# A change to a kernel

A Trainium2 kernel in raw Bass. Each change is traced through the code before it is run; then its result is given, and at the end why.

## The inputs

From the reference program:

~~~python
D_MODEL = 1024
BATCH = 1
SEQ = 512
DEPTH = 1
HEAD_DIM = 64
N_HEADS = 8
N_KV_HEADS = 2
GROUP = N_HEADS // N_KV_HEADS
WINDOW = 128
BLOCK = 128
ATTN_SCALE = HEAD_DIM ** -0.5
ATTN_WIDTH = N_HEADS * HEAD_DIM
KV_WIDTH = N_KV_HEADS * HEAD_DIM
CONV_GROUPS = 8
CONV_WIDTH = CONV_GROUPS * 64
CONV_K = 3
IN_WIDTH = ATTN_WIDTH + 2 * KV_WIDTH + 3 * CONV_WIDTH + 2 * D_MODEL
D_FF = 2816
FFN_CONV_K = 3
NORM_EPS = 1e-5
DEPTH_2 = 2
CHUNK = 64
MIX_WIDTH = D_MODEL
ATT_HEADS = 8
ATT_HEAD_DIM = 64
ATT_WIDTH = ATT_HEADS * ATT_HEAD_DIM
LEFT_CHUNKS = 8
BAND = (LEFT_CHUNKS + 1) * CHUNK
REL_CLIP = 256
RET_HEADS = 4
RET_HEAD_DIM = 128
RET_WIDTH = RET_HEADS * RET_HEAD_DIM
SPLIT_WIDTHS = (ATT_WIDTH, ATT_WIDTH, ATT_WIDTH, ATT_WIDTH,
                RET_WIDTH, RET_WIDTH, RET_WIDTH, RET_WIDTH)
IN_WIDTH_2 = sum(SPLIT_WIDTHS)
EPS = 1e-6
ROPE_BASE = 10000.0
NEG_INF = -1e30
_drawn_inputs = setup_inputs
def setup_inputs(seed=0):
    out = dict(first_inputs(seed))
    for name, value in second_inputs(seed + 1).items():
        if name != "x":
            out[name + "_2"] = value
    return out
def setup_inputs(seed=0):
    import zlib
    import numpy as np
    out = dict(_drawn_inputs(seed))
    spreads = {}
    factors = {'sinks': 7.599, 'ffn_norm': 2.922, 'rel_bias_2': 8.0, 'final_gain_2': 2.867}
    for name, (base, spread) in spreads.items():
        noise = np.random.default_rng([zlib.crc32(name.encode()), seed]).standard_normal(out[name].shape)
        drawn = base * np.exp(spread * noise) if base else spread * noise
        out[name] = __import__('jax').numpy.asarray(drawn.astype(out[name].dtype))
    for name, factor in factors.items():
        out[name] = (out[name] * factor).astype(out[name].dtype)
    return out
~~~

## The kernel

This version passes the check below. Parts that the changes do not touch are left out, as marked.

~~~python
from contextlib import ExitStack
import numpy as np
import concourse.bass as bass
from concourse import mybir
F32 = mybir.dt.float32
F32R = mybir.dt.float32r
I32 = mybir.dt.int32
ALU = mybir.AluOpType
ACT = mybir.ActivationFunctionType
P = 128
SEQ = 512
NB = SEQ // P
D = 1024
KT = D // P
# ... lines 15 to 19 left out
EPS1, EPS2 = 1e-5, 1e-6
RET_HEADS, RET_DIM = 4, 128
FF_PASSES = FT // 2
IN1, BRANCH, OUT1, UP, DOWN = 0, 34, 42, 50, 94
IN2, OUT2, LAYER_UNITS = 116, 148, 40
# ... lines 25 to 31 stand in the diff
ATT1 = 20
C_MIX, C_BIN, C_FFN, C_FIN, C_GAIN, C_FGAIN, C_CONV = 0, 8, 42, 50, 58, 74, 82
N_COLS = 94
THREE_FIRST, THREE_UNITS = 8, 15
def main_bank(u):
    layer_unit = (u - IN2) % LAYER_UNITS
    if u >= IN2 and THREE_FIRST <= layer_unit < THREE_FIRST + THREE_UNITS:
# ... lines 39 to 42 left out
def emptied(u):
    return u + 1 if u < DOWN else u - IN2 + DOWN + 8 + 1
# ... lines 45 to 57 left out
def two_pi_parts(scale):
    rest, parts = 2 * np.pi * scale, []
# ... lines 60 to 69 left out
):
# ... lines 71 to 81 left out
    ident = keep("ident", [P, P], F32)
# ... lines 83 to 86 left out
    raw = keep("raw", [P, 2, 8, 256], F32)
    w_hi = keep("w_hi", [P, 4, 8, P], F32R)
    w_lo = keep("w_lo", [P, 4, 8, P], F32R)
    h = keep("h", [P, KT, SEQ], F32)
    x_hi = keep("x_hi", [P, KT, SEQ], F32R)
    x_lo = keep("x_lo", [P, KT, SEQ], F32R)
# ... lines 93 to 110 left out
    r_tok = keep("r_tok", [P, 2, NB], F32)
    unused = keep("unused", [P, 1], F32)
    region = (placed[0] + K - 1) // K * K
    def at(name, shape, dt, kb):
        size = int(np.prod(shape[1:])) * 4
        end = region + int(kb * K) + size
        assert end <= 229344, (name, end - 229344)
        return nc.alloc_sbuf_tensor_at(name, shape, dt, offset=region + int(kb * K))
# ... lines 119 to 133 left out
    q1 = at("q1", [P, 4, SEQ], F32, 64)
# ... lines 135 to 137 left out
    v_raw = at("v_raw", [P, SEQ], F32, 82)
# ... lines 139 to 143 left out
    g_hi = at("g_hi", [P, FT, SEQ], F32R, 0)
    g_lo = at("g_lo", [P, FT, SEQ], F32R, 44)
    up_in = at("up_in", [P, 2, SEQ + 2], F32, 88)
    gate_y = at("gate_y", [P, 2, SEQ], F32, 92.0625)
# ... lines 148 to 154 stand in the diff
    rv = at("rv", [P, NB, SEQ], F32, 44)
    rel = at("rel", [P, 8, SEQ], F32, 52)
    decay = at("decay", [P, RET_HEADS, SEQ], F32, 68)
    cos_t = at("cos_t", [P, SEQ], F32, 92)
# ... lines 159 to 162 left out
    swapped = at("swapped", [P, SEQ], F32, 78)
# ... lines 164 to 173 left out
    main = [nc.alloc_psum_tensor(f"main{i}", [P, SEQ], F32) for i in range(4)]
    aux = [nc.alloc_psum_tensor(f"aux{i}", [P, SEQ], F32) for i in range(4)]
# ... lines 176 to 183 left out
    def sem(name):
        return nc.alloc_semaphore(name)
# ... lines 186 to 188 left out
    raw_loaded = [sem("raw_loaded0"), sem("raw_loaded1")]
# ... lines 190 to 194 left out
    hi_ready = sem("hi_ready")
    lo_ready = sem("lo_ready")
    unit_done = sem("unit_done")
    bank_empty = sem("bank_empty")
# ... lines 199 to 205 left out
    x_ready = sem("x_ready")
# ... lines 207 to 210 left out
    norm_inverted = sem("norm_inverted")
    root_ready = sem("root_ready")
    diagonal_ready = sem("diagonal_ready")
    factor_spread = sem("factor_spread")
    factor_ready = sem("factor_ready")
    decay_loaded = sem("decay_loaded")
# ... lines 217 to 222 stand in the diff
    conv_ready = sem("conv_ready")
    scored = sem("scored")
    peaked = sem("peaked")
    peak_ready = sem("peak_ready")
# ... lines 227 to 231 left out
    mixed_read = sem("mixed_read")
# ... lines 233 to 246 left out
    rotated = sem("rotated")
# ... lines 248 to 250 left out
    ret_read = sem("ret_read")
# ... lines 252 to 286 left out
    def snapped(engine, values):
        return [v if isinstance(v, int) else engine.snap(v) for v in values]
    def pass_taps(j, i):
        return taps[:].rearrange("p (j g i c) -> p j g i c", j=3, g=2, c=2)[:, j, :, bass.ds(i, 1), :]\
# ... lines 291 to 296 stand in the diff
        return i // NB, i % NB
    block_cm = nc.Block()
    block = block_cm.__enter__()
    @block.sync
    def _(sp):
        def panel(n, first, second):
            if n >= 2:
                sp.wait_ge(lo_ready, 2 * n - 2)
            load(n % 2, first, second)
        def load(slot, first, second):
            sp.dma_start(raw[:, slot, 0:4, :], first).then_inc(raw_loaded[slot], 16)
            sp.dma_start(raw[:, slot, 4:8, :], second).then_inc(raw_loaded[slot], 16)
        def projection(n, w, c0):
            panel(n, tile_rows(w, 0, 4, c0, 256), tile_rows(w, 4, 4, c0, 256))
        def x_chunk(c):
            sp.dma_start(x_rows[:, :, 256 * c:256 * c + 256],
                         x[0, :, 256 * c:256 * c + 256].rearrange("(b p) d -> p b d", p=P))\
                .then_inc(x_loaded[c], 16)
        def small_loads():
            rows = lambda v: v.rearrange("(t p) -> t p", p=P)
            sp.dma_start(vec_rows[C_BIN:C_FFN, :], rows(b_in[0])).then_inc(vec_loaded, 16)
            sp.dma_start(vec_rows[C_FFN:C_FIN, :], rows(ffn_norm[0])).then_inc(vec_loaded, 16)
            sp.dma_start(vec_rows[C_FIN:C_GAIN, :], rows(final_norm)).then_inc(vec_loaded, 16)
            sp.dma_start(vec_rows[C_GAIN:C_FGAIN, :],
                          norm_gain_2.rearrange("l (t p) -> (l t) p", p=P)).then_inc(vec_loaded, 16)
            sp.dma_start(vec_rows[C_FGAIN:C_CONV, :], rows(final_gain_2)).then_inc(vec_loaded, 16)
# ... lines 323 to 326 left out
            sp.dma_start(sink_cols[:], sinks.to_broadcast((P, 8))).then_inc(vec_loaded, 16)
            sp.dma_start(bias_rows[:], rel_bias_2.rearrange("l h r -> (l h) r")).then_inc(bias_loaded, 16)
# ... lines 329 to 331 left out
        for i in range(17):
# ... lines 333 to 338 left out
            if i == 6:
                sp.wait_ge(band_ready, 1)
                sp.dma_start(band_rows, band[:]).then_inc(band_stored, 16)
        for i in range(4):
            panel(BRANCH // 2 + i, tile_rows(w_attn_branch[0], 0, 4, 256 * i, 256),
                  tile_rows(w_conv_branch[0], 0, 4, 256 * i, 256))
        for i in range(4):
            projection(OUT1 // 2 + i, w_out[0], 256 * i)
        with sp.Fori(0, FF_PASSES) as i:
            counts = snapped(sp, [4 * i + UP - 2, 4 * i + UP])
            columns = snapped(sp, [256 * i, 256 * i + D_FF])
            for part in range(2):
                halves = [w_up[0][512 * j:512 * j + 512, bass.ds(columns[part], 256)]
                          .rearrange("(k p) c -> p k c", p=P) for j in range(2)]
                sp.wait_ge(lo_ready, counts[part])
                load((UP // 2 + part) % 2, *halves)
        for i in range(11):
            pair = []
            for j in (2 * i, 2 * i + 1):
                half, k = j // 11, 2 * (j % 11)
                rows = tile_rows(w_down[0], k, 2, 512 * half, 512)
                pair.append(rows.rearrange("p k (c n) -> p k c n", c=2))
            n = DOWN // 2 + i
            sp.wait_ge(lo_ready, 2 * n - 2)
            for j in range(2):
# ... lines 364 to 373 stand in the diff
            sp.wait_ge(out_ready, b + 1)
            sp.dma_start(out[0, b * P:(b + 1) * P, :], out_rows[:, b, :]).then_inc(out_stored, 16)
        sp.wait_ge(out_stored, 16 * NB)
    @block.tensor
    def _(pe):
        def products(u, bank, rows, right_hi, right_lo, first, last, waits=None):
            for j, r in enumerate(rows):
                if waits:
                    waits(j)
                hi, lo = w_hi[:, u % 4, r, :], w_lo[:, u % 4, r, :]
                pe.matmul(bank, hi, right_hi[j], start=first and j == 0, stop=False)
                pe.matmul(bank, hi, right_lo[j], start=False, stop=False)
                done = pe.matmul(bank, lo, right_hi[j], start=False, stop=last and j == len(rows) - 1)
            return done
        def operands_wait(u):
            pe.wait_ge(lo_ready, u + 1)
            if u >= 4:
                pe.wait_ge(bank_empty, emptied(last_use(u)))
        def project(u, phase, order=tuple(range(KT)), middle=None, hi=x_hi, lo=x_lo, ready=x_ready,
                    wait=False):
            operands_wait(u)
            bank = main[main_bank(u)][:]
            def tile_wait(j):
                if wait:
                    pe.wait_ge(ready, KT * phase + j + 1)
            for part in range(2):
                some = order[4 * part:4 * part + 4]
                done = products(u, bank, some, [hi[:, k, :] for k in some], [lo[:, k, :] for k in some],
                                part == 0, part == 1, lambda j, part=part: tile_wait(4 * part + j))
                if part == 0 and middle:
                    middle()
            done.then_inc(unit_done, 1)
        def sum_tokens(column, *squared):
            for b in range(NB):
                for j, tile in enumerate(squared):
                    done = pe.matmul(aux[3][:, column + b:column + b + 1], tile[:, b * P:(b + 1) * P],
                                     mean[:, 0:1], start=j == 0, stop=j == len(squared) - 1)
            return done
        def sum_norm(count, norms=1):
            pe.wait_ge(sq_added, count)
            if norms == 2:
                pe.wait_ge(final_added, KT)
            for which in range(norms):
                done = sum_tokens(NB * which, sum_sq[:, which, :])
            done.then_inc(norm_summed, 1)
# ... lines 419 to 422 left out
                             start=False, stop=True)
        def spread_factor(index):
            pe.wait_ge(diagonal_ready, index + 1)
# ... lines 426 to 434 stand in the diff
            if i >= 1:
                pe.wait_ge(mixed_read, i)
            for j, kb in enumerate(blocks):
                for half in range(2):
                    rows = slice(64 * half, 64 * half + 64)
                    done = pe.matmul(aux[3][rows, 0:P], value(kb, half),
                                     turned[:, half, j * P:(j + 1) * P],
                                     start=j == 0, stop=j == len(blocks) - 1)
            done.then_inc(mixed, 1)
        def turn(i, n, soft):
            if i >= 1:
                pe.wait_ge(turned_ready, i)
            for half in range(2):
                pe.wait_ge(probs_ready, 2 * i + half + 1)
                for j in range(n):
                    done = pe.transpose(turned_block(n, half, j),
                                        soft(i, half, n * P)[:, j * P:(j + 1) * P], ident[:])
                done.then_inc(probs_turned, 1)
# ... lines 453 to 468 left out
        pe.transpose(aux[3][:, 0:KT], vec_rows[0:KT, :], ident[0:KT, 0:KT]).then_inc(vec_turned, 1)
        def turn_x(k):
# ... lines 471 to 475 left out
            for b in range(NB):
                done = pe.transpose(aux[k % 4][:, b * P:(b + 1) * P], x_rows[:, b, k * P:(k + 1) * P],
                                    ident[:])
            done.then_inc(x_turned, 1)
        turn_x(0)
        turn_x(1)
        for k in range(KT):
            if k + 2 < KT:
                turn_x(k + 2)
            if k == 6:
# ... lines 486 to 488 left out
                for a in range(2):
                    done = pe.transpose(aux[0][:, 128 + 66 * a:194 + 66 * a], tap_rows[:, a, :],
                                        ident[0:66, 0:66])
                done.then_inc(vec_turned, 1)
            pe.wait_ge(x_ready, k + 1)
            for u in range(2):
                if k == 0:
                    pe.wait_ge(lo_ready, u + 1)
                done = products(u, main[u][:], [k], [x_hi[:, k, :]], [x_lo[:, k, :]], k == 0, k == KT - 1)
                if k == KT - 1:
                    done.then_inc(unit_done, 1)
        blocks1 = lambda s: [b for b in (s % NB - 1, s % NB) if b >= 0]
        query1 = lambda s: q1[:, s // NB, (s % NB) * P:(s % NB + 1) * P]
# ... lines 502 to 505 left out
        for u in range(IN1 + 2, BRANCH):
            if u == ATT1:
                pe.wait_ge(v_ready, 1)
            attends = ATT1 <= u < ATT1 + 10
            project(u, 0, middle=(lambda u=u: slot1(first_slot(u))) if attends
                    else (lambda: sum_norm(KT)) if u == 2 else None)
            if attends:
                slot1(first_slot(u) + 1)
            if u == 2:
# ... lines 515 to 521 stand in the diff
                pe.wait_ge(attn_ready, 4)
                pe.wait_ge(conv_ready, 4)
                pe.wait_ge(mixed_read, 16)
            products(u, main[u % 4][:], range(4), [attn_hi[:, k, :] for k in range(4)],
                     [attn_lo[:, k, :] for k in range(4)], True, True)
            products(u, aux[u % 4][:], range(4, 8), [conv_hi[:, k, :] for k in range(4)],
                     [conv_lo[:, k, :] for k in range(4)], True, True).then_inc(unit_done, 1)
        for u in range(OUT1, UP):
            project(u, 0, hi=merged_hi, lo=merged_lo, ready=merged_ready, wait=u == OUT1)
        for u in range(UP, UP + 4):
            project(u, 1, wait=u == UP)
            if u == UP:
                sum_norm(2 * KT)
            if u == UP + 1:
                spread_factor(1)
        with pe.Fori(1, FF_PASSES) as i:
            weights = snapped(pe, [4 * i + UP + part + 1 for part in range(4)])
            banks = snapped(pe, [4 * i + UP + part - 3 for part in range(4)])
            for part in range(4):
                u = UP + part
                pe.wait_ge(lo_ready, weights[part])
                pe.wait_ge(bank_empty, banks[part])
                products(u, main[u % 4][:], range(KT), [x_hi[:, k, :] for k in range(KT)],
                         [x_lo[:, k, :] for k in range(KT)], True, True).then_inc(unit_done, 1)
        for u in range(DOWN, IN2):
            panel, c = divmod(u - DOWN, 2)
            pe.wait_ge(lo_ready, u + 1)
            for j in (2 * panel, 2 * panel + 1):
                half, k = j // 11, 2 * (j % 11)
                if half == 1 and k == 0 and c == 0:
                    pe.wait_ge(bank_empty, emptied(DOWN - 1))
                pe.wait_ge(g_ready, k + 2)
                for ch in range(2):
                    bank = (main if half else aux)[2 * c + ch][:]
                    done = products(u, bank, [4 * (j % 2) + ch, 4 * (j % 2) + 2 + ch],
                                    [g_hi[:, k, :], g_hi[:, k + 1, :]], [g_lo[:, k, :], g_lo[:, k + 1, :]],
                                    k == 0, k == FT - 2)
            done.then_inc(unit_done, 1)
        blocks2 = lambda s: list(range(s % NB + 1))
        query2 = lambda s: q2[:, s // NB, (s % NB) * P:(s % NB + 1) * P]
        key2 = lambda s: k2[:, s // NB, 0:(s % NB + 1) * P]
        value2 = lambda s: (lambda kb, half: v2[:, kb, s // NB * P + 64 * half:s // NB * P + 64 * half + 64])
        for layer in range(LAYERS):
            u0 = IN2 + LAYER_UNITS * layer
            def slot2(s, layer=layer):
                attention_slot(s, 16 + 16 * layer, blocks2, query2, key2, value2, soft2, turned2)
            def ret_mix(r, layer=layer):
# ... lines 569 to 578 stand in the diff
            def ret_slot(r, layer=layer):
                n = 16 * layer + r
                if 1 <= r <= 16:
                    ret_mix(r - 1)
                if r >= 6 and (r - 6) % 4 == 0:
                    head = (r - 6) // 4
                    pe.wait_ge(ret_squared, 4 * layer + head + 1)
                    if head:
                        pe.wait_ge(ret_normed, 4 * layer + head)
                    sum_tokens(0, squares[:, head % 2, :]).then_inc(ret_summed, 1)
                if r < 16:
                    head, j = divmod(r, NB)
# ... lines 591 to 636 stand in the diff
                    spread_diagonal().then_inc(ret_spread, 1)
                project(u0 + 32 + i, layer, hi=y_hi, lo=y_lo, ready=y_ready, wait=i == 0,
                        middle=spread_last if i == 0 else None)
                if layer == LAYERS - 1 and i >= 1:
# ... lines 641 to 644 left out
                    for b in range(NB):
                        done = pe.transpose(aux[turn_out % 2][:, b * P:(b + 1) * P],
                                            scaled[:, turn_out % 2, b * P:(b + 1) * P], ident[:])
                    done.then_inc(out_turned, 1)
        pe.wait_ge(scaled_ready, KT)
        pe.wait_ge(out_copied, KT - 2)
        for b in range(NB):
            done = pe.transpose(aux[1][:, b * P:(b + 1) * P], scaled[:, 1, b * P:(b + 1) * P], ident[:])
        done.then_inc(out_turned, 1)
# ... lines 654 to 657 left out
    def _(act):
# ... lines 659 to 661 left out
        def preload(function):
            act.activation(unused[:], ident[:, 0:1], function)
        act.wait_ge(ident_ready, 1)
        preload(ACT.Copy)
        def split(u, loaded=None, done=None):
            if u >= UNITS:
                return
            n = u // 2
# ... lines 670 to 677 stand in the diff
        def square(n, k, two=False):
            last_use = n if n % KT == 0 else n - 1
            if last_use >= 1:
                act.wait_ge(sq_added, last_use)
            if two:
                if n > 2 * KT + 1:
                    act.wait_ge(final_added, n - 2 * KT - 1)
                act.activation(gained[:, n % 2, :], h[:, k, :], ACT.Square,
                               scale=cols[:, C_FIN + k:C_FIN + k + 1])
            act.activation(squares[:, n % 2, :], h[:, k, :], ACT.Square)\
                .then_inc(sq_ready, 1)
        def norm_root(index, norms):
            act.wait_ge(norm_inverted, index + 1)
            act.activation(r_tok[:, 0:norms, :], r_tok[:, 0:norms, :], ACT.Sqrt).then_inc(root_ready, 1)
        def spread(index, target):
            act.wait_ge(factor_spread, index + 1)
            act.activation(target[:], aux[3][:], ACT.Copy).then_inc(factor_ready, 1)
        def exps(i, n, soft, sink=None):
            for half in range(2):
                act.wait_ge(peak_ready, 2 * i + half + 1)
                negative = neg_peak[:, i % 2, half:half + 1]
                if sink is not None:
                    head = sink + half
# ... lines 701 to 705 left out
        def copy_turned(i, n, turned):
            if i >= 1:
                act.wait_ge(mixed, i)
            if n <= 2:
                act.wait_ge(probs_turned, 2 * i + 2)
                both = aux[2][:].rearrange("p (h s) -> p h s", h=2)
                done = act.activation(turned[:, :, 0:n * P], both[:, :, 0:n * P], ACT.Copy)
            else:
# ... lines 714 to 716 left out
                done = act.activation(turned[:, 1, 0:n * P], main[3][:, 0:n * P], ACT.Copy)
            done.then_inc(turned_ready, 1)
# ... lines 719 to 741 left out
        def attn_round(t):
            act.wait_ge(mixed_read, 4 * t + 4)
            act.activation(attn_hi[:, t, :], q1[:, t, :], ACT.Copy).then_inc(attn_hi_ready, 1)
        for u in range(IN1, BRANCH):
# ... lines 746 to 753 left out
            if u < 6:
                act.wait_ge(bank_empty, u + 1)
                row = q1[:, u, :] if u < 4 else k_raw[:] if u == 4 else v_raw[:]
                if u == 4:
                    steps.then(act.activation(row, row, ACT.Identity, bias=bias))
                    steps.settle()
                    for g in range(2):
                        for half in range(2):
                            done = act.activation(k_twice[64 * half:64 * half + 64, g, :],
# ... lines 763 to 780 left out
        def open_gates(m):
            act.wait_ge(bank_empty, 18 + 8 + m + 1)
            for g in range(2):
                tile = 8 * g + m
                done = act.activation(gates[:, tile, :], gates[:, tile, :], ACT.Sigmoid,
# ... lines 786 to 803 left out
        def finish_gate(part, count):
            target = gate_y[:, part, :]
# ... lines 806 to 811 left out
        def feed_forward(i, first):
# ... lines 813 to 820 left out
            for part in range(4):
# ... lines 822 to 831 left out
                act.activation((gate_y if part < 2 else val_y)[:, part % 2, :],
                               up_in[:, part % 2, 2:SEQ + 2], ACT.Copy,
                               scale=last_taps[:, 0, part // 2, part % 2:part % 2 + 1])\
# ... lines 835 to 849 left out
        for u in range(DOWN, IN2):
            act.wait_ge(unit_done, u + 1)
# ... lines 852 to 858 left out
            if panel in (5, 10):
                n0 = (0 if panel == 5 else 4) + 2 * c
                for n in (n0, n0 + 1):
                    k = DOWN_ORDER[n]
                    act.wait_ge(bank_empty, DOWN + n + 1)
# ... lines 864 to 870 left out
        for layer in range(LAYERS):
            u0 = IN2 + LAYER_UNITS * layer
            def slot2(s, layer=layer):
                attention_slot(s, 16 + 16 * layer, blocks2, soft2, turned2, lambda s: None)
            def ret_norm(head, layer=layer):
                act.wait_ge(ret_read, 4 * layer + head + 1)
                act.activation(squares[:, head % 2, :], rq[:, head, :], ACT.Square)\
                    .then_inc(ret_squared, 1)
            def ret_root(head, layer=layer):
                act.wait_ge(ret_inverted, 4 * layer + head + 1)
                act.activation(r_tok[:, 0, :], r_tok[:, 0, :], ACT.Sqrt).then_inc(ret_root_ready, 1)
            def slot(s, layer=layer):
                if ATT2 <= s < ATT2 + 19:
                    slot2(s - ATT2)
                r = s - 43
                if 4 <= r <= 16 and r % 4 == 0:
                    ret_norm(r // 4 - 1)
                if r >= 7 and (r - 7) % 4 == 0:
                    ret_root((r - 7) // 4)
            act.wait_ge(unit_done, u0)
# ... lines 891 to 893 left out
            act.dma_start(rel[:], src).then_inc(rel_loaded, 16)
            if layer == 0:
                act.dma_start(decay[:].rearrange("p h s -> p (h s)"),
# ... lines 897 to 913 stand in the diff
                slot(2 * i + 1)
                if i == 31:
                    preload(ACT.Silu)
# ... lines 917 to 927 stand in the diff
                    act.activation(gate2[:, u % 4, :], gate2[:, u % 4, :], ACT.Silu)\
                        .then_inc(silu_ready, 1)
                if i >= 25:
                    t = i - 25
                    act.wait_ge(y_made, 8 * layer + t + 1)
                    act.activation(y_hi[:, t, :], gate2[:, (u - 1) % 4, :], ACT.Copy)\
                        .then_inc(y_hi_ready, 1)
            act.wait_ge(y_made, 8 * layer + 8)
            act.activation(y_hi[:, 7, :], gate2[:, (u0 + 31) % 4, :], ACT.Copy).then_inc(y_hi_ready, 1)
            split(u0 + 35)
            if layer == LAYERS - 1:
                preload(ACT.Sqrt)
            for i in range(8):
                u = u0 + 32 + i
                act.wait_ge(unit_done, u + 1)
                split(u + 4)
                act.wait_ge(bank_empty, emptied(u))
# ... lines 945 to 947 left out
                else:
                    square(n, i)
                    if i >= 1:
                        act.wait_ge(out_turned, i)
                        act.activation(out_rows[:, :, (i - 1) * P:i * P],
                                       aux[(i - 1) % 2][:].rearrange("p (b d) -> p b d", b=NB), ACT.Copy)\
                            .then_inc(out_copied, 1)
        act.wait_ge(out_turned, KT)
        act.activation(out_rows[:, :, (KT - 1) * P:], aux[1][:].rearrange("p (b d) -> p b d", b=NB),
                       ACT.Copy).then_inc(out_copied, 1)
        norm_root(4, 1)
    @block.vector
    def _(dve):
        steps = Steps(dve, vector_step)
        def split(u, rounded=None, done=None):
            if u >= UNITS:
                return
            n = u // 2
# ... lines 966 to 972 stand in the diff
            dve.scalar_tensor_tensor(x_lo[:, k, :], h[:, k, :], gain, x_hi[:, k, :].bitcast(F32),
                                     ALU.mult, ALU.subtract).then_inc(x_ready, 1)
        def invert_norm(index, eps, two=False):
            dve.wait_ge(norm_summed, index + 1)
            steps.then(dve.tensor_scalar(r_tok[:, 0, :], aux[3][:, 0:NB], eps, None, ALU.add))
            steps.settle()
            if two:
                steps.then(dve.scalar_tensor_tensor(r_tok[:, 1, :], r_tok[:, 0, :], EPS2,
                                                    aux[3][:, NB:2 * NB], ALU.mult, ALU.add))
                steps.settle()
            norms = slice(0, 2 if two else 1)
            dve.reciprocal(r_tok[:, norms, :], r_tok[:, norms, :]).then_inc(norm_inverted, 1)
        def make_diagonal(which, ready=diagonal_ready):
            for b in range(NB):
                steps.then(dve.tensor_scalar(diag_hi[:, b, :], ident[:], r_tok[:, which, b:b + 1], None,
                                             ALU.mult))
            steps.settle()
            for b in range(NB):
                done = dve.scalar_tensor_tensor(diag_lo[:, b, :], ident[:], r_tok[:, which, b:b + 1],
                                                diag_hi[:, b, :].bitcast(F32), ALU.mult, ALU.subtract)
            done.then_inc(ready, 1)
        def apply_factor(u, target, scale=None):
            if scale is None:
                dve.tensor_tensor(target, main[main_bank(u)][:], factor[:], ALU.mult).then_inc(bank_empty, 1)
            else:
                dve.scalar_tensor_tensor(target, main[main_bank(u)][:], scale, factor[:], ALU.mult, ALU.mult)\
                    .then_inc(bank_empty, 1)
        def soften(i, n, table, scale, start, soft):
# ... lines 1001 to 1007 left out
            for half in range(2):
                dve.wait_ge(peaked, 2 * i + half + 1)
                dve.tensor_scalar(neg_peak[:, i % 2, half:half + 1], peak[:, i % 2, half:half + 1],
                                  -1.0, None, ALU.mult).then_inc(peak_ready, 1)
        def read_mixed(i, t, b, target):
            dve.wait_ge(mixed, i + 1)
            dve.tensor_copy(target[:, t, b * P:(b + 1) * P], aux[3][:, 0:P]).then_inc(mixed_read, 1)
# ... lines 1015 to 1098 left out
        for u in range(IN1, BRANCH):
# ... lines 1100 to 1105 left out
            target = targets[u] if u < 12 else targets[u - 6] if u < 18 else gates[:, u - 18, :]
# ... lines 1107 to 1269 left out
        for layer in range(LAYERS):
            u0 = IN2 + LAYER_UNITS * layer
# ... lines 1272 to 1281 left out
            def norm_head(head, layer=layer):
                dve.wait_ge(ret_spread, 4 * layer + head + 1)
                dve.tensor_tensor(rq[:, head, :], aux[3][:], rq[:, head, :], ALU.mult)\
                    .then_inc(ret_normed, 1)
            def ret_slot(r, layer=layer):
                n = 16 * layer + r
                if r < 16:
                    head, j = divmod(r, NB)
# ... lines 1290 to 1293 left out
                    dve.tensor_tensor(decayed[:, r % 2, 0:width], aux[r % 2][:, 0:width],
                                      decay[:, head, 0:width], ALU.mult).then_inc(ret_decayed, 1)
                if r >= 4 and r % 4 == 0 and r <= 16:
                    head = r // 4 - 1
                    dve.wait_ge(ret_mixed, 16 * layer + r)
                    dve.tensor_copy(rq[:, head, :], aux[2][:]).then_inc(ret_read, 1)
                if r >= 6 and (r - 6) % 4 == 0:
                    head = (r - 6) // 4
                    dve.wait_ge(ret_summed, 4 * layer + head + 1)
# ... lines 1303 to 1305 left out
                    dve.reciprocal(r_tok[:, 0, :], r_tok[:, 0, :]).then_inc(ret_inverted, 1)
# ... lines 1307 to 1311 left out
            def slot(s):
                if ATT2 <= s < ATT2 + 19:
                    if s == ATT2:
                        dve.wait_ge(masked, layer + 1)
                    slot2(s - ATT2)
                if s >= 43:
                    if s == 43 and layer == 0:
                        dve.wait_ge(decay_loaded, 16)
                    ret_slot(s - 43)
            def rotate_straight(n):
                dve.wait_ge(swap_ready, n + 1)
                dve.tensor_tensor(straight[:], straight[:], cos_t[:], ALU.mult)\
                    .then_inc(straight_ready, 1)
            def gate_tile(t, u, layer=layer):
                dve.wait_ge(silu_ready, 2 * 11 + 8 * layer + t + 1)
                source = q2[:, t, :] if t < 4 else rq[:, t - 4, :]
                if t >= 4:
                    dve.wait_ge(ret_normed, 4 * layer + t - 3)
                dve.tensor_tensor(gate2[:, u % 4, :], gate2[:, u % 4, :], source, ALU.mult)\
                    .then_inc(y_made, 1)
            def gate_rest(t, u, layer=layer):
                dve.wait_ge(y_hi_ready, 8 * layer + t + 1)
                dve.tensor_tensor(y_lo[:, t, :], gate2[:, u % 4, :], y_hi[:, t, :].bitcast(F32),
                                  ALU.subtract).then_inc(y_ready, 1)
            for i in range(32):
# ... lines 1337 to 1364 stand in the diff
                        dve.wait_ge(rotated, n)
                    apply_factor(u, straight[:])
                else:
# ... lines 1368 to 1377 stand in the diff
                    dve.scalar_tensor_tensor(h[:, k, :], h[:, k, :], cols[:, C_FIN + k:C_FIN + k + 1],
                                             swapped[:], ALU.mult, ALU.mult)
                if i >= 25:
# ... lines 1381 to 1384 left out
            gate_tile(7, u0 + 31)
            gate_rest(6, u0 + 30)
            dve.wait_ge(y_made, 8 * layer + 8)
            gate_rest(7, u0 + 31)
            split(u0 + 35)
            for i in range(8):
                u = u0 + 32 + i
                dve.wait_ge(unit_done, u + 1)
                split(u + 4)
                add_residual(u, i, main[u % 4][:])
# ... lines 1395 to 1397 left out
                else:
                    dve.wait_ge(bank_empty, emptied(u))
                    if i >= 2:
                        dve.wait_ge(out_turned, i - 1)
                    dve.tensor_scalar(scaled[:, i % 2, :], h[:, i, :], cols[:, C_FGAIN + i:C_FGAIN + i + 1],
                                      None, ALU.mult).then_inc(scaled_ready, 1)
            if layer < LAYERS - 1:
                dve.wait_ge(bank_empty, emptied(u0 + 39))
                input_rest(3 * KT + 7, 7, cols[:, C_GAIN + KT + 7:C_GAIN + KT + 8])
        invert_norm(4, EPS2)
        dve.wait_ge(root_ready, 5)
# ... lines 1409 to 1413 left out
    def _(pool):
# ... lines 1415 to 1429 left out
        def gather(n0, norms_read, tiles=KT):
            for k in range(tiles):
                tile = squares[:, k % 2, :]
                pool.wait_ge(sq_ready, n0 + k + 1)
# ... lines 1434 to 1437 left out
                else:
                    pool.wait_ge(sq_added, n0 + k)
# ... lines 1440 to 1444 left out
        pool.wait_ge(unit_done, UP)
        pool.memset(up_in[:, :, 0:2], 0.0).then_inc(ident_ready, 1)
        gather(2 * KT, 2)
        for layer in range(LAYERS):
            pool.wait_ge(rel_loaded, 16 * (layer + 1))
            pool.memset(rel[0:64, :, 0:64], MASKED).then_inc(masked, 1)
            for n in range(8 * layer, 8 * layer + 8):
                pool.wait_ge(swap_ready, n + 1)
                if n == 0:
                    pool.wait_ge(rotary_ready, 2)
# ... lines 1455 to 1461 stand in the diff
_INS = ["x", "mix_norm", "w_in", "b_in", "sinks", "conv_w", "w_attn_branch", "w_conv_branch", "w_out",
        "ffn_norm", "w_up", "ffn_conv_w", "w_down", "final_norm", "positions_2", "norm_gain_2",
        "w_in_2", "w_out_2", "rel_bias_2", "final_gain_2"]
_OUT = ((1, 512, 1024), "float32")
def kernel(**inputs):
# ... lines 1467 to 1472 left out
    for name in _INS:
        a = _np.ascontiguousarray(inputs[name])
        arrays[f"in_{name}_dram"] = a
        args.append(nc.dram_tensor(f"in_{name}_dram", a.shape, _mybir.dt.from_np(a.dtype),
                                   kind="ExternalInput").ap())
    shape, dtype = _OUT
    args.append(nc.dram_tensor("out_dram", shape, _mybir.dt.from_np(_np.dtype(dtype)),
                               kind="ExternalOutput").ap())
# ... lines 1481 to 1483 left out
~~~

## The check

Each version is built for the chip and then run in the instruction-level simulator with its race detector on. The run must end, and the outputs must be finite and agree with the reference within bounds. A version can fail by a data race, a semaphore race, a deadlock, NaN or inf, wrong values, a read of memory that it has not written, or a refusal by the build. The simulator fills memory that was never written with NaN and refuses most reads of bytes that still belong to an earlier tile.

## Change 1, to the kernel above

~~~diff
--- before.py
+++ after.py
@@ -25,7 +25,11 @@
 UNITS = IN2 + 2 * LAYER_UNITS
 LAYERS = 2
 IN1_TILES = [0, 1, 2, 3, 4, 5, 6, 7, 10, 11, 14, 15, 8, 9, 12, 13, 16, 17] + list(range(18, 34))
-IN2_PANELS = [256 * i for i in list(range(6)) + list(range(8, 14)) + [6, 7, 14, 15]]
+VALUE_UNITS = 8
+VALUE_COLUMNS = (1024, 3072)
+IN2_PANELS = [256 * i for i in (0, 2, 1, 3, 8, 10, 9, 11, 6, 7, 14, 15)]
+KEY_UNITS = (10, 11, 14, 15)
+ROTATED_TILES = ("q0", "q1", "k0", "k1", "q2", "q3", "k2", "k3")
 DOWN_ORDER = [0, 2, 1, 3, 4, 6, 5, 7]
 ATT2 = 22
 SPREAD_SLOTS = (9, 13, 17)
@@ -148,7 +152,6 @@
     val_y = squares
     q2 = at("q2", [P, 4, SEQ], F32, 0)
     k2 = at("k2", [P, 4, SEQ], F32, 8)
-    v2_raw = at("v2_raw", [P, 2, SEQ], F32, 16)
     v2 = at("v2", [P, NB, SEQ], F32, 20)
     rq = at("rq", [P, 4, SEQ], F32, 28)
     rk = at("rk", [P, 4, SEQ], F32, 36)
@@ -217,6 +220,7 @@
     pos_loaded = sem("pos_loaded")
     biased = sem("biased")
     v_turned = sem("v_turned")
+    value_rows_done = sem("value_rows_done")
     v_ready = sem("v_ready")
     conv_made = sem("conv_made")
     conv_hi_ready = sem("conv_hi_ready")
@@ -291,6 +295,15 @@
             .rearrange("p j g i c -> p j g (i c)")
     def tile_rows(w, k0, kn, c0, cn):
         return w[k0 * P:(k0 + kn) * P, c0:c0 + cn].rearrange("(k p) c -> p k c", p=P)
+    def in_rows(u):
+        return u >= IN2 and (u - IN2) % LAYER_UNITS < VALUE_UNITS
+    def raw_unit(u):
+        if in_rows(u):
+            return raw[:, u // 2 % 2, 4 * (u % 2):4 * (u % 2) + 4, :].rearrange("p r (a c) -> p (r a) c", a=2)
+        return raw[:, u // 2 % 2, :, (u % 2) * P:(u % 2 + 1) * P]
+    def weight_rows(u, k):
+        return [w[:, u % 4, 4 * (k % 2):4 * (k % 2) + 4, :].rearrange("p r c -> p (r c)")
+                for w in (w_hi, w_lo)]
     def first_slot(u):
         return 2 * (u - ATT1)
     def att_step(i):
@@ -364,10 +377,17 @@
                 dst = raw[:, n % 2, 4 * j:4 * j + 4, :].rearrange("p (k c) n -> p k (c n)", c=2)
                 src = pair[j].rearrange("p k c n -> p k (c n)")
                 sp.dma_start(dst, src).then_inc(raw_loaded[n % 2], 16)
+        def rows_panel(n, w, pair, column):
+            sp.wait_ge(lo_ready, 2 * n - 2)
+            for e in range(2):
+                sp.dma_start(raw[:, n % 2, 4 * e:4 * e + 4, :].rearrange("p (k r) c -> p k (r c)", k=2),
+                             tile_rows(w, 2 * (pair + e), 2, column, 512)).then_inc(raw_loaded[n % 2], 16)
         for layer in range(LAYERS):
             n0 = (IN2 + LAYER_UNITS * layer) // 2
-            for i in range(16):
-                projection(n0 + i, w_in_2[layer], IN2_PANELS[i])
+            for i in range(4):
+                rows_panel(n0 + i, w_in_2[layer], 2 * (i % 2), VALUE_COLUMNS[i // 2])
+            for i in range(4, 16):
+                projection(n0 + i, w_in_2[layer], IN2_PANELS[i - 4])
             for i in range(4):
                 projection(n0 + 16 + i, w_out_2[layer], 256 * i)
         for b in range(NB):
@@ -426,9 +446,9 @@
             if index == 3:
                 pe.wait_ge(factor_ready, 3)
             spread_diagonal().then_inc(factor_spread, 1)
-        def turn_v(source, index, bank):
+        def turn_v():
             for b in range(NB):
-                done = pe.transpose(bank[:, b * P:(b + 1) * P], source[:, b * P:(b + 1) * P], ident[:])
+                done = pe.transpose(aux[3][:, b * P:(b + 1) * P], v_raw[:, b * P:(b + 1) * P], ident[:])
             done.then_inc(v_turned, 1)
         def mix(i, step, blocks, value, turned):
             pe.wait_ge(turned_ready, i + 1)
@@ -515,7 +535,7 @@
                 spread_factor(0)
             if u == 6:
                 pe.wait_ge(biased, 6)
-                turn_v(v_raw, 0, aux[3])
+                turn_v()
         for u in range(BRANCH, OUT1):
             operands_wait(u)
             if u == BRANCH:
@@ -569,10 +589,8 @@
                 n = 16 * layer + r
                 head, j = divmod(r, NB)
                 pe.wait_ge(ret_decayed, n + 1)
-                if j == 0:
-                    if n:
-                        pe.wait_ge(ret_read, 4 * layer + head)
-                    pe.wait_ge(v_ready, 1 + 8 * layer + 4 + head + 1)
+                if j == 0 and n:
+                    pe.wait_ge(ret_read, 4 * layer + head)
                 pe.matmul(aux[2][:, j * P:SEQ], rv[:, j, head * P:(head + 1) * P],
                           decayed[:, r % 2, 0:SEQ - j * P], start=j == 0, stop=j == NB - 1,
                           skip_group_check=True).then_inc(ret_mixed, 1)
@@ -591,46 +609,59 @@
                     if n >= 2:
                         pe.wait_ge(ret_decayed, n - 1)
                     if j == 0:
-                        pe.wait_ge(rotated, 8 * layer + 4 + head + 1)
+                        pe.wait_ge(rotated, 8 * layer + ROTATED_TILES.index(f"k{head}") + 1)
                     pe.matmul(aux[r % 2][:, 0:SEQ - j * P], rk[:, head, j * P:(j + 1) * P],
                               rq[:, head, j * P:SEQ], start=True, stop=True).then_inc(ret_scored, 1)
                 if r in SPREAD_SLOTS:
                     pe.wait_ge(ret_diagonal, 4 * layer + SPREAD_SLOTS.index(r) + 1)
                     spread_diagonal().then_inc(ret_spread, 1)
-            for i in range(32):
+            def value_products(u, b, k):
+                bank = main[b][:]
+                hi, lo = weight_rows(u, k)
+                x, rest = [t[:, k, b * P:(b + 1) * P] for t in (x_hi, x_lo)]
+                pe.matmul(bank, x, hi, start=k == 0, stop=False)
+                pe.matmul(bank, rest, hi, start=False, stop=False)
+                return pe.matmul(bank, x, lo, start=False, stop=k == KT - 1)
+            for i in range(VALUE_UNITS):
+                u, pair = u0 + i, (2 * (i % 4), 2 * (i % 4) + 1)
+                pe.wait_ge(lo_ready, u + 1)
+                if i % 4 < 3:
+                    for k in pair:
+                        if i < 4:
+                            pe.wait_ge(x_ready, KT * (2 + layer) + (k + 1 if layer else 4 if k < 4 else 8))
+                        for b in range(NB):
+                            if k == 0:
+                                pe.wait_ge(bank_empty, emptied(u - 4 + b))
+                            done = value_products(u, b, k)
+                else:
+                    if i < 4:
+                        pe.wait_ge(x_ready, KT * (3 + layer))
+                    for b in range(NB):
+                        for k in pair:
+                            done = value_products(u, b, k)
+                        if b < NB - 1:
+                            done.then_inc(value_rows_done, 1)
+                done.then_inc(unit_done, 1)
+                if i == 1:
+                    sum_norm((3 + layer) * KT, 2 - layer)
+                if i == 3:
+                    spread_factor(2 + 2 * layer)
+                if i == 5 and layer == 0:
+                    spread_factor(3)
+            for i in range(VALUE_UNITS, 32):
                 u = u0 + i
-                def slot(s, i=i, layer=layer):
-                    if s % 2 == 0 and 9 <= s // 2 <= 12 or s % 2 == 0 and 21 <= s // 2 <= 24:
-                        t = s // 2 - 9 if s // 2 <= 12 else s // 2 - 21 + 4
-                        pe.wait_ge(bank_empty, emptied(u0 + s // 2 - 1))
-                        if t == 4:
-                            pe.wait_ge(mixed_read, 16 * (layer + 2))
-                        if t != 0:
-                            pe.wait_ge(v_ready, 1 + 8 * layer + t)
-                        turn_v(v2_raw[:, (s // 2 - 1) % 2, :], t, aux[3])
+                def slot(s, layer=layer):
                     if ATT2 <= s < ATT2 + 19:
-                        if s == ATT2 + 3:
-                            pe.wait_ge(v_ready, 1 + 8 * layer + 4)
+                        t, b = att_step(s - ATT2)
+                        if s < ATT2 + 16 and b == 0:
+                            pe.wait_ge(bank_empty, emptied(u0 + KEY_UNITS[t]))
                         slot2(s - ATT2)
                     if s >= 43:
-                        if s == 49:
-                            pe.wait_ge(v_ready, 1 + 8 * layer + 8)
                         ret_slot(s - 43)
-                order = tuple(DOWN_ORDER) if layer == 0 else tuple(range(KT))
-                def middle(i=i, layer=layer):
+                def middle(i=i):
                     slot(2 * i)
-                    if i == 1 and layer == 1:
-                        sum_norm(4 * KT)
-                    if i == 2 and layer == 1:
-                        spread_factor(4)
-                    if i == 3 and layer == 0:
-                        spread_factor(3)
-                project(u, 2 + layer, order=order, wait=i == 0, middle=middle)
+                project(u, 2 + layer, middle=middle)
                 slot(2 * i + 1)
-                if i == 1 and layer == 0:
-                    sum_norm(3 * KT, 2)
-                if i == 2 and layer == 0:
-                    spread_factor(2)
             for i in range(8):
                 def spread_last(layer=layer):
                     pe.wait_ge(ret_diagonal, 4 * layer + RET_HEADS)
@@ -670,8 +701,7 @@
             act.wait_ge(raw_loaded[n % 2], 32 * (n // 2 + 1) if loaded is None else loaded)
             if u >= 4:
                 act.wait_ge(unit_done, u - 3 if done is None else done)
-            act.activation(w_hi[:, u % 4, :, :], raw[:, n % 2, :, (u % 2) * P:(u % 2 + 1) * P],
-                           ACT.Copy).then_inc(hi_ready, 1)
+            act.activation(w_hi[:, u % 4, :, :], raw_unit(u), ACT.Copy).then_inc(hi_ready, 1)
         def input_tile(n, k, gain):
             act.activation(x_hi[:, k, :], h[:, k, :], ACT.Copy, scale=gain).then_inc(x_hi_ready, 1)
             square(n, k)
@@ -897,17 +927,19 @@
                               constants[:, 0:RET_HEADS * SEQ]).then_inc(decay_loaded, 16)
             for i in range(32):
                 u = u0 + i
-                if 9 <= i <= 12 or 21 <= i <= 24:
-                    t = i - 9 if i <= 12 else i - 21
-                    act.wait_ge(v_turned, 1 + 8 * layer + (t if i <= 12 else 4 + t) + 1)
-                    target = (v2 if i <= 12 else rv)[:, :, t * P:(t + 1) * P]
-                    act.activation(target, aux[3][:].rearrange("p (b d) -> p b d", b=NB), ACT.Copy)\
-                        .then_inc(v_ready, 1)
+                if i == 3:
+                    for b in range(NB):
+                        if b < NB - 1:
+                            act.wait_ge(value_rows_done, 6 * layer + b + 1)
+                        else:
+                            act.wait_ge(unit_done, u + 1)
+                        act.activation(v2[:, b, :], main[b][:], ACT.Copy,
+                                       scale=r_tok[:, 1 - layer, b:b + 1]).then_inc(bank_empty, 1)
                 slot(2 * i)
-                if 13 <= i < 21:
+                if 17 <= i < 25:
                     act.wait_ge(bank_empty, emptied(u - 1))
-                    if layer or i > 13:
-                        act.wait_ge(rotated, 8 * layer + i - 13)
+                    if layer or i > 17:
+                        act.wait_ge(rotated, 8 * layer + i - 17)
                     act.activation(swapped[0:64, :], straight[64:128, :], ACT.Copy)
                     act.activation(swapped[64:128, :], straight[0:64, :], ACT.Copy)\
                         .then_inc(swap_ready, 1)
@@ -917,11 +949,12 @@
                 act.wait_ge(unit_done, u + 1)
                 if i < 31:
                     split(u + 4)
-                if i == 0:
+                if i == 1:
                     norm_root(2 + layer, 2 - layer)
+                if i == 3:
                     spread(2 + 2 * layer, factor)
-                    if layer == 0:
-                        spread(3, swapped)
+                if i == 5 and layer == 0:
+                    spread(3, swapped)
                 if i >= 24:
                     n = 8 * layer + i - 24
                     act.wait_ge(bank_empty, emptied(u))
@@ -966,7 +999,7 @@
             dve.wait_ge(hi_ready, u + 1 if rounded is None else rounded)
             if u >= 4:
                 dve.wait_ge(unit_done, u - 3 if done is None else done)
-            dve.tensor_tensor(w_lo[:, u % 4, :, :], raw[:, n % 2, :, (u % 2) * P:(u % 2 + 1) * P],
+            dve.tensor_tensor(w_lo[:, u % 4, :, :], raw_unit(u),
                               w_hi[:, u % 4, :, :].bitcast(F32), ALU.subtract).then_inc(lo_ready, 1)
         def input_rest(n, k, gain):
             dve.wait_ge(x_hi_ready, n + 1)
@@ -1337,28 +1370,27 @@
                 u = u0 + i
                 slot(2 * i)
                 slot(2 * i + 1)
-                if 13 <= i < 21:
-                    rotate_straight(8 * layer + i - 13)
+                if 17 <= i < 25:
+                    rotate_straight(8 * layer + i - 17)
+                if i == 7:
+                    for b in range(NB):
+                        if b < NB - 1:
+                            dve.wait_ge(value_rows_done, 6 * layer + 3 + b + 1)
+                        else:
+                            dve.wait_ge(unit_done, u + 1)
+                        dve.tensor_scalar(rv[:, b, :], main[b][:], r_tok[:, 1 - layer, b:b + 1], None,
+                                          ALU.mult).then_inc(bank_empty, 1)
                 dve.wait_ge(unit_done, u + 1)
-                if i == 0:
-                    split(u + 4)
-                    invert_norm(2 + layer, EPS2 if layer else EPS1, two=layer == 0)
-                    dve.wait_ge(root_ready, 3 + layer)
-                    make_diagonal(1 - layer)
-                    dve.wait_ge(factor_ready, 3 + 2 * layer)
-                    if layer == 0:
-                        make_diagonal(0)
-                if i < 4:
-                    apply_factor(u, q2[:, i, :], 0.125)
-                elif i < 8:
-                    apply_factor(u, k2[:, i - 4, :])
-                elif i < 12 or 20 <= i < 24:
-                    v_tile = i - 8 if i < 12 else i - 16
-                    if v_tile >= 2:
-                        dve.wait_ge(v_turned, 8 * layer + v_tile)
-                    apply_factor(u, v2_raw[:, i % 2, :])
-                elif i < 20:
-                    n = 8 * layer + i - 12
+                if i < VALUE_UNITS:
+                    pass
+                elif i < 16:
+                    t = 2 * ((i - 8) // 4) + i % 2
+                    if i % 4 < 2:
+                        apply_factor(u, q2[:, t, :], 0.125)
+                    else:
+                        apply_factor(u, k2[:, t, :])
+                elif i < 24:
+                    n = 8 * layer + i - 16
                     if n == 0:
                         dve.wait_ge(rotary_ready, 2)
                     if n:
@@ -1368,10 +1400,19 @@
                     if i >= 28:
                         dve.wait_ge(y_ready, 8 * layer + i - 27)
                     apply_factor(u, gate2[:, u % 4, :])
-                if 0 < i < 31:
+                if i < 31:
                     split(u + 4)
-                if layer == 0 and 2 <= i < 10:
-                    k = i - 2
+                if i == 1:
+                    invert_norm(2 + layer, EPS2 if layer else EPS1, two=layer == 0)
+                    dve.wait_ge(root_ready, 3 + layer)
+                    make_diagonal(1 - layer)
+                if i == 4 and layer == 0:
+                    dve.wait_ge(factor_ready, 3)
+                    make_diagonal(0)
+                if i == 7 and layer:
+                    dve.wait_ge(factor_ready, 5)
+                if layer == 0 and 6 <= i < 14:
+                    k = i - 6
                     if k == 0:
                         dve.wait_ge(factor_ready, 4)
                         dve.wait_ge(x_ready, 3 * KT)
@@ -1455,7 +1496,8 @@
                 steps.then(pool.tensor_tensor(swapped[:], swapped[:], sin_t[:], ALU.mult))
                 steps.settle()
                 pool.wait_ge(straight_ready, n + 1)
-                target = (rq if n % 8 < 4 else rk)[:, n % 4, :]
+                kind, head = ROTATED_TILES[n % 8]
+                target = (rq if kind == "q" else rk)[:, int(head), :]
                 pool.tensor_tensor(target, straight[:], swapped[:], ALU.add).then_inc(rotated, 1)
             gather((3 + layer) * KT, 3 + layer, tiles=KT if layer < LAYERS - 1 else KT - 1)
     block_cm.__exit__(None, None, None)
~~~

### Trace

1. The hunks, in diff order.
   - Constants: `VALUE_UNITS = 8`, `VALUE_COLUMNS`, a twelve-entry `IN2_PANELS`, `KEY_UNITS`, `ROTATED_TILES`.
   - `v2_raw` goes; `value_rows_done` arrives.
   - `in_rows`, `raw_unit`, `weight_rows`: views of `raw`, `w_hi`, `w_lo`.
   - SP: `rows_panel` loads four value panels per layer.
   - PE: `turn_v` keeps only `v_raw`; `v_ready` waits leave `ret_mix`; `rotated` is indexed by name; `value_products` fills main[0..3]; norm and spread calls move.
   - ACT: `split` uses `raw_unit`; `v2` is written at i == 3; swaps move to 17..24; `norm_root` to i == 1; spreads to 3 and 5.
   - DVE: `rv` is written at i == 7; norm, diagonals, rotation and h scaling move.
   - Pool: the rotation target goes by name.

2. Do load and view agree? SP panel i = 0 takes k-tiles 0,1 (e = 0) and 2,3 (e = 1); panel 1 takes 4,5 and 6,7. Each e fills four `raw` rows of 256, two per tile. Unit 1 reads rows 4..7 as [P, 8, 128]; `weight_rows(u, 3)` takes rows 4..7 of that view, 512 columns of tile 3. Columns 1024 and 3072 are the third and seventh of the 512-wide splits, v and rv. `lo_ready >= 2 * n - 2` covers both units of panel n-2. Closed.

3. Are the products legal and correct? Stationary is `x_hi[:, k, b*P:(b+1)*P]`, 128 by 128; moving is 512 wide; both are float32r in SBUF; the output is one whole bank. `start=k == 0` clears only main[b]. Four groups in four banks do not clear each other's bits, by the zero-region rule of the Trainium skill's PSUM page. The last unit goes b by b with k = 6, 7, so `stop` is on k = 7. Closed.

4. Do the bank counts hold? At i = 0 of layer 0 the waits are `emptied(112 + b)` = 99 + b; DOWN's n = 4 + b gives DOWN + 4 + b + 1 = 99 + b. ACT raises four at i = 3, DVE four at i = 7, eight for eight units. At i = 4 PE waits `emptied(u0 + b)`, ACT's increment for that bank. In layer 1, 152 + b is bank b modulo 4. ACT increments follow `value_rows_done`, which follows PE's waits, and DVE's follow ACT's through PE. `value_rows_done` gains six per layer, matching 6*layer + b + 1 and 6*layer + 3 + b + 1. `last_use` is left out, but for the first later projection into bank b it should give u0 + 4 + b. Closed.

5. Are tiles ready? Layer 0 waits for 4 or 8 beyond 16, since `DOWN_ORDER` finishes {0,1,2,3} first. Layer 1 waits k + 1. Closed by those counts.

6. Can the norm chain lock? PE sums after unit 1; DVE i = 1 splits, inverts and waits `root_ready`; ACT i = 1 takes the root. Units 2 and 3 already have weights. PE spreads after unit 3 on `diagonal_ready` 3, ACT copies at i = 3, DVE rebuilds the diagonals at i = 4 after `factor_ready` 3, PE spreads again after unit 5, ACT copies at i = 5, and DVE waits 4 at i = 6. Layer 1 waits 5 at i = 7. The first `apply_factor` is at i = 8. No cycle.

7. Who orders ACT's new read of `r_tok`? The reader is `act.activation(v2[:, b, :], main[b][:], ACT.Copy, scale=r_tok[:, 1 - layer, b:b + 1])` at the top of i = 3. The last writer of those bytes is ACT's own `act.activation(r_tok[:, 0:norms, :], ..., ACT.Sqrt).then_inc(root_ready, 1)` at the end of i = 1. Between them ACT waits on `unit_done` u0 + 3, the `raw_loaded` and `unit_done` of `split(u0 + 6)`, then `value_rows_done`.
   - `unit_done` u0 + 3 and `value_rows_done` come from PE units 2 and 3, which wait on `lo_ready` u0 + 3 and u0 + 4, raised before DVE reached i = 1, and on `x_ready`.
   - `spread_factor(2 + 2 * layer)`, where PE first depends on the root, comes after unit 3.
   - The `raw_loaded` of panel u0/2 + 3 needs `lo_ready` u0 + 4, again earlier.
   So no wait that ACT passes depends on `root_ready`. What remains is ACT's program order, with one `split` activation between.

8. Is program order enough? The Trainium skill's VectorE page measures a stale per-partition operand after a same-engine write with no semaphore, ScalarE's accumulator into `scale` included. It also says that one intervening DVE op removes the effect, so the chip might read correctly here; for ScalarE with an intervening op the skill does not say. The kernel itself orders such pairs: ACT has `steps.then(...)`, `steps.settle()` between writing k_raw and reading it, and DVE's `gate_tile` waits on `ret_normed`, its own increment. A detector that goes by semaphores sees a write and a read of `r_tok` unordered. This remains open as a race.

9. DVE's read of `r_tok` at i = 7 follows `dve.wait_ge(root_ready, 3 + layer)`. The next overwrite of `r_tok`, in `ret_slot` r = 6 at s = 49, comes after both readers through `bank_empty` and `unit_done`. Closed.

10. Is `v2` or `rv` read early? PE unit 4 waits on ACT's four increments, so `v2` is complete. Slot s = 22 (i = 11) waits `emptied(u0 + 10)`, beyond DVE's four, so `rv` is complete and main[3] is free. `rv` now lives from i = 7 at 44..52 KB; the places of soft2 and turned2 are left out, so an overlap there cannot be judged. Later heads start at s = 26, 30, 34 (i = 13, 15, 17) and wait for units 11, 14, 15, which DVE has finished by then without passing PE. Closed as far as printed.

11. Rotation: units 16..23 give q0 q1 k0 k1 q2 q3 k2 k3, as `ROTATED_TILES` says. Head 2 starts at s = 51 and needs `rotated` 7, from DVE's i = 23; head 3 at s = 55 needs 8, from i = 24. Head 1 at s = 47 needs 4, from i = 20. DVE's slot 47, before `rotate_straight(6)`, needs only PE's `ret_mix(3)` after unit 23. No cycle. The `swapped` reads in h scaling end at i = 13, before ACT's swap at 17.

12. Data layout, counts and waits between engines close throughout. The one access without an ordering semaphore is ACT's scale read of `r_tok` after its own square root; it is met in layer 0 at i = 3, on every schedule, and again in layer 1. The forecast is a data race report there; the doubt is whether the detector takes ACT's own order, with one activation between, as enough.

Verdict before the run: it fails with a data race (chance of passing: 40 in 100).

### Result

The version failed with a data race.

~~~text
RaceCondition: Single-core race (core 0)
READ(r_tok_75) without proper synchronization with prior op WRITE(r_tok_75) which is Activation instruction #416, but this READ is only synchronized with Activation instructions through #415.
Prior Instruction I-6706 : ACT Activation wait:S[norm_inverted]>=3 out=[dt.float32@r_tok_75_set:[[8, 128], [1, 8]]] in=[dt.float32@r_tok_75_set:[[8, 128], [1, 8]], 0, 1, 0] func=ActivationFunctionType.Sqrt  update:S[root_ready]++1
Current Instruction I-6712 : ACT Activation wait:S[value_rows_done]>=1 out=[dt.float32@v2_108_set:[[2048, 128], [1, 512]]] in=[dt.float32@main0_set:[[512, 128], [1, 512]], 0, dt.float32@r_tok_75_set+4:[[8, 128], [1, 1]], 0] func=ActivationFunctionType.Copy  update:S[bank_empty]++1
~~~

## Trying a fix

Steps 7 and 8 found this. The prior `Sqrt` (#416, `root_ready`, third norm) and the current `v2` `Copy` from `main0` (`r_tok` +4, layer 0, b = 0) are that pair; the synchronized view stops at #415. The repair must wait for `root_ready` before the reader, once per layer.

~~~diff
--- before.py
+++ after.py
@@ -929,4 +929,5 @@
                 u = u0 + i
                 if i == 3:
+                    act.wait_ge(root_ready, 3 + layer)
                     for b in range(NB):
                         if b < NB - 1:
~~~

`norm_root(2 + layer, 2 - layer)` raises `root_ready` to 3 + layer at i == 1, the count DVE already awaits, so the wait orders all four scale reads after the square root. ACT issued that increment earlier, so no cycle arises. DVE's `rv` reads already have this wait. The remaining risk is a fault that the first report hid, most likely an overlap of `rv`, now live from i == 7, with `soft2` or `turned2`, whose places are not printed. Chance of passing: 82 in 100.

The patched version passed the check.

The run confirms that the one missing wait was what the check rejected; the patched version was not run on a chip. The patch cures the fault: the wait counts the square root's own increment. It gives up no part of the change, only ACT's freedom to start the copies before the root completes. The overlap of `rv` with `soft2` or `turned2` was a guess at left-out lines, and no such fault showed.

## Why change 1 failed

The deciding rule, as the message applies it: an earlier ACT compute instruction is not complete for a later ACT reader until a wait or an explicit drain says so. ACT's chain reaches one instruction short because DVE raises `norm_inverted` after `split(u0 + 5)`, which proves ACT's split before the root complete, likely the last one counted. Before the change only DVE read this root, behind its own `root_ready` wait. Chip harm is unsettled (not run).

The trace in hindsight. The forecast was right. Step 7 decided it, by following each wait ACT passes and finding none that depends on `root_ready`; step 8 named the missing completion wait. One clause is too narrow: step 11 says that DVE's slot 47 needs only `ret_mix(3)`, but the same `ret_slot(4)` also reads `aux[0]`, PE's score of r = 4, which waits for `rotated` 4; that comes from i = 20, so the finding of no cycle stands. The counts recompute: `emptied(112 + b)` is 99 + b, `value_rows_done` gains six per layer, and `rotated` needs 7 and 8 for heads 2 and 3.

The result settles step 8's open doubt: the detector does not accept ACT's program order, even with one activation between. The layer 1 repeat named in step 12 is not in the failing version's message; the patched version's wait covers it with 3 + layer.

Step 4 rested partly on the unseen `last_use`, step 10 on unseen placements, and step 11's finding of no cycle on unseen DVE waits. The patched version clears these for the simulator.

To carry over. When a change makes an engine read a value that the same engine wrote earlier, as a per-partition scale or as any other operand, check that an explicit drain stands between or that some wait before the read depends on the completion of that write, through its own increment or that of a later compute instruction on the same engine; the other waits in between may stop one instruction short.
